# Layer-norm residual sum and scaled rows kept in PSUM, with the square sums split by half row and some of the warm-up matmuls moved to another bank

A Trainium2 kernel in raw Bass, reviewed for correctness before it was run.

## The reference

~~~python
import math
import jax, jax.numpy as jnp
from jax import lax
import numpy as np
D_MODEL = 1024
BATCH = 1
SEQ = 256
DEPTH = 2
CHUNK = 64
D_MIX = D_MODEL
D_LRU = D_MIX // 2
LRU_BLOCKS = 8
LRU_BLOCK = D_LRU // LRU_BLOCKS
CONV_WIDTH = 4
LRU_C = 8.0
D_ATTN = D_MIX - D_LRU
HEAD_DIM = 64
N_Q_HEADS = D_ATTN // HEAD_DIM
N_KV_HEADS = 2
Q_PER_KV = N_Q_HEADS // N_KV_HEADS
D_KV = N_KV_HEADS * HEAD_DIM
WINDOW = 128
WINDOW_CHUNKS = WINDOW // CHUNK
BAND = WINDOW_CHUNKS * CHUNK
ROT_DIM = HEAD_DIM // 4
ROPE_THETA = 500000.0
MASK_VALUE = -1e30
OFF_GATE = D_LRU
OFF_Q = 2 * D_LRU
OFF_K = OFF_Q + D_ATTN
OFF_V = OFF_K + D_KV
D_IN = OFF_V + D_KV
D_FF = 2816
N_EXPERTS = 8
TOP_K = 2
D_FF_EXPERT = 2816
MOE_BLOCK = 256
N_DENSE = (DEPTH + 1) // 2
N_MOE = DEPTH // 2
DEEPNORM_ALPHA = (2 * DEPTH) ** 0.25
DEEPNORM_BETA = (8 * DEPTH) ** -0.25
LN_EPS = 1e-5
kernel_name = 'hybrid_rglru_swa_moe_deepnorm'
F32 = jnp.float32
def layer_norm(x, g, b):
    xf = x.astype(F32)
    mu = jnp.mean(xf, axis=-1, keepdims=True)
    var = jnp.mean(jnp.square(xf - mu), axis=-1, keepdims=True)
    return ((xf - mu) * lax.rsqrt(var + LN_EPS) * g.astype(F32) + b.astype(F32)).astype(x.dtype)
def causal_depthwise_conv(u, w, b):
    y = lax.conv_general_dilated(u, w[:, None, :].astype(u.dtype), window_strides=(1,),
                                 padding=[(CONV_WIDTH - 1, 0)],
                                 dimension_numbers=('NWC', 'WIO', 'NWC'),
                                 feature_group_count=u.shape[-1])
    return y + b.astype(u.dtype)
def rg_lru(u, wa, ba, wx, bx, lam):
    B, S, _ = u.shape
    uf = u.astype(F32)
    ub = uf.reshape(B, S, LRU_BLOCKS, LRU_BLOCK)
    r = jax.nn.sigmoid(jnp.einsum('bshi,hij->bshj', ub, wa.astype(F32)).reshape(B, S, D_LRU) + ba.astype(F32))
    i = jax.nn.sigmoid(jnp.einsum('bshi,hij->bshj', ub, wx.astype(F32)).reshape(B, S, D_LRU) + bx.astype(F32))
    log_a = -LRU_C * r * jax.nn.softplus(-lam.astype(F32))
    a = jnp.exp(log_a)
    b = jnp.sqrt(-jnp.expm1(2.0 * log_a)) * (i * uf)
    def combine(c1, c2):
        a1, b1 = c1
        a2, b2 = c2
        return a1 * a2, a2 * b1 + b2
    _, h = lax.associative_scan(combine, (a, b), axis=1)
    return h.astype(u.dtype)
def rope_partial(t, cos, sin):
    half = ROT_DIM // 2
    c = cos[None, :, None, :].astype(t.dtype)
    s = sin[None, :, None, :].astype(t.dtype)
    t1 = t[..., :half]
    t2 = t[..., half:ROT_DIM]
    return jnp.concatenate([t1 * c - t2 * s, t2 * c + t1 * s, t[..., ROT_DIM:]], axis=-1)
def chunk_window_attention(q, k, v, sink):
    B, S = q.shape[:2]
    nc = S // CHUNK
    qc = q.reshape(B, nc, CHUNK, N_KV_HEADS, Q_PER_KV, HEAD_DIM)
    def band(t):
        t = t.reshape(B, nc, CHUNK, N_KV_HEADS, HEAD_DIM)
        tp = jnp.pad(t, ((0, 0), (WINDOW_CHUNKS - 1, 0), (0, 0), (0, 0), (0, 0)))
        return jnp.concatenate([tp[:, j:j + nc] for j in range(WINDOW_CHUNKS)], axis=2)
    kb = band(k)
    vb = band(v)
    scores = jnp.einsum('bcqgrd,bckgd->bcgrqk', qc, kb).astype(F32) * (1.0 / math.sqrt(HEAD_DIM))
    key_chunk = (jnp.arange(nc)[:, None] - (WINDOW_CHUNKS - 1)
                 + (jnp.arange(BAND) // CHUNK)[None, :])
    valid = (key_chunk >= 0)[None, :, None, None, None, :]
    scores = jnp.where(valid, scores, MASK_VALUE)
    sk = sink.astype(F32).reshape(1, 1, N_KV_HEADS, Q_PER_KV, 1, 1)
    m = jnp.maximum(jnp.max(scores, axis=-1, keepdims=True), sk)
    p = jnp.exp(scores - m)
    p = p / (jnp.sum(p, axis=-1, keepdims=True) + jnp.exp(sk - m))
    out = jnp.einsum('bcgrqk,bckgd->bcqgrd', p.astype(v.dtype), vb)
    return out.reshape(B, S, N_Q_HEADS * HEAD_DIM)
def hybrid_mixer(x, w_in, conv_w, conv_b, wa, ba, wx, bx, lam, sink, w_out, cos, sin):
    B, S, _ = x.shape
    proj = x @ w_in
    u = proj[..., :OFF_GATE]
    gate = proj[..., OFF_GATE:OFF_Q]
    q = proj[..., OFF_Q:OFF_K].reshape(B, S, N_Q_HEADS, HEAD_DIM)
    k = proj[..., OFF_K:OFF_V].reshape(B, S, N_KV_HEADS, HEAD_DIM)
    v = proj[..., OFF_V:].reshape(B, S, N_KV_HEADS, HEAD_DIM)
    y_lru = jax.nn.gelu(gate) * rg_lru(causal_depthwise_conv(u, conv_w, conv_b), wa, ba, wx, bx, lam)
    y_attn = chunk_window_attention(rope_partial(q, cos, sin), rope_partial(k, cos, sin), v, sink)
    return jnp.concatenate([y_lru, y_attn], axis=-1) @ w_out
def swiglu(x, wg, wu, wd):
    return (jax.nn.silu(x @ wg) * (x @ wu)) @ wd
def moe_swiglu(x, router_w, router_b, wg, wu, wd):
    B, S, D = x.shape
    n_tok = B * S
    n_assign = n_tok * TOP_K
    n_blocks = n_assign // MOE_BLOCK + N_EXPERTS
    n_rows = n_blocks * MOE_BLOCK
    xt = x.reshape(n_tok, D)
    logits = xt.astype(F32) @ router_w.astype(F32) + router_b.astype(F32)
    top_logit, top_idx = lax.top_k(logits, TOP_K)
    top_w = jax.nn.softmax(top_logit, axis=-1)
    e_flat = top_idx.reshape(-1)
    tok_flat = jnp.arange(n_assign, dtype=jnp.int32) // TOP_K
    w_flat = top_w.reshape(-1)
    order = jnp.argsort(e_flat)
    e_sorted = e_flat[order]
    tok_sorted = tok_flat[order]
    w_sorted = w_flat[order]
    counts = jnp.sum(jax.nn.one_hot(e_flat, N_EXPERTS, dtype=jnp.int32), axis=0)
    starts = jnp.cumsum(counts) - counts
    padded = (counts + MOE_BLOCK - 1) // MOE_BLOCK * MOE_BLOCK
    pstarts = jnp.cumsum(padded) - padded
    pends = pstarts + padded
    dest = pstarts[e_sorted] + jnp.arange(n_assign, dtype=jnp.int32) - starts[e_sorted]
    row_tok = jnp.zeros((n_rows,), jnp.int32).at[dest].set(tok_sorted)
    row_w = jnp.zeros((n_rows,), F32).at[dest].set(w_sorted)
    block_start = jnp.arange(n_blocks, dtype=jnp.int32) * MOE_BLOCK
    block_e = jnp.minimum(jnp.sum(block_start[:, None] >= pends[None, :], axis=1), N_EXPERTS - 1)
    def expert_block(args):
        tok, w, e = args
        xb = xt[tok]
        h = jax.nn.silu(xb @ wg[e]) * (xb @ wu[e])
        return (h @ wd[e]).astype(F32) * w[:, None]
    y = lax.map(expert_block, (row_tok.reshape(n_blocks, MOE_BLOCK),
                               row_w.reshape(n_blocks, MOE_BLOCK), block_e))
    out = jnp.zeros((n_tok, D), F32).at[row_tok].add(y.reshape(n_rows, D))
    return out.astype(x.dtype).reshape(B, S, D)
def setup_inputs(seed: int = 0) -> dict:
    key = jax.random.key(seed)
    ks = jax.random.split(key, 24)
    def nrm(k, shape, scale):
        return jax.random.normal(k, shape, F32) * scale
    x = nrm(ks[0], (BATCH, SEQ, D_MODEL), 1.0)
    ln1_g = 1.0 + nrm(ks[1], (DEPTH, D_MODEL), 0.02)
    ln1_b = nrm(ks[2], (DEPTH, D_MODEL), 0.02)
    w_in = nrm(ks[3], (DEPTH, D_MODEL, D_IN), D_MODEL ** -0.5)
    w_in = w_in.at[..., OFF_V:].multiply(DEEPNORM_BETA)
    conv_w = nrm(ks[4], (DEPTH, CONV_WIDTH, D_LRU), CONV_WIDTH ** -0.5)
    conv_b = nrm(ks[5], (DEPTH, D_LRU), 0.02)
    lru_wa = nrm(ks[6], (DEPTH, LRU_BLOCKS, LRU_BLOCK, LRU_BLOCK), LRU_BLOCK ** -0.5)
    lru_ba = nrm(ks[7], (DEPTH, D_LRU), 0.02)
    lru_wx = nrm(ks[8], (DEPTH, LRU_BLOCKS, LRU_BLOCK, LRU_BLOCK), LRU_BLOCK ** -0.5)
    lru_bx = nrm(ks[9], (DEPTH, D_LRU), 0.02)
    a_c = jax.random.uniform(ks[10], (DEPTH, D_LRU), F32, 0.9, 0.999)
    sig = a_c ** (1.0 / LRU_C)
    lru_lambda = jnp.log(sig) - jnp.log1p(-sig)
    attn_sink = nrm(ks[11], (DEPTH, N_Q_HEADS), 0.5)
    w_out = nrm(ks[12], (DEPTH, D_MIX, D_MODEL), D_MIX ** -0.5 * DEEPNORM_BETA)
    ln2_g = 1.0 + nrm(ks[13], (DEPTH, D_MODEL), 0.02)
    ln2_b = nrm(ks[14], (DEPTH, D_MODEL), 0.02)
    ffn_w_gate = nrm(ks[15], (N_DENSE, D_MODEL, D_FF), D_MODEL ** -0.5)
    ffn_w_up = nrm(ks[16], (N_DENSE, D_MODEL, D_FF), D_MODEL ** -0.5)
    ffn_w_down = nrm(ks[17], (N_DENSE, D_FF, D_MODEL), D_FF ** -0.5 * DEEPNORM_BETA)
    router_w = nrm(ks[18], (N_MOE, D_MODEL, N_EXPERTS), D_MODEL ** -0.5)
    router_b = nrm(ks[19], (N_MOE, N_EXPERTS), 0.01)
    exp_w_gate = nrm(ks[20], (N_MOE, N_EXPERTS, D_MODEL, D_FF_EXPERT), D_MODEL ** -0.5)
    exp_w_up = nrm(ks[21], (N_MOE, N_EXPERTS, D_MODEL, D_FF_EXPERT), D_MODEL ** -0.5)
    exp_w_down = nrm(ks[22], (N_MOE, N_EXPERTS, D_FF_EXPERT, D_MODEL), D_FF_EXPERT ** -0.5 * DEEPNORM_BETA)
    return {'x': x, 'ln1_g': ln1_g, 'ln1_b': ln1_b, 'w_in': w_in, 'conv_w': conv_w, 'conv_b': conv_b,
            'lru_wa': lru_wa, 'lru_ba': lru_ba, 'lru_wx': lru_wx, 'lru_bx': lru_bx, 'lru_lambda': lru_lambda,
            'attn_sink': attn_sink, 'w_out': w_out, 'ln2_g': ln2_g, 'ln2_b': ln2_b,
            'ffn_w_gate': ffn_w_gate, 'ffn_w_up': ffn_w_up, 'ffn_w_down': ffn_w_down,
            'router_w': router_w, 'router_b': router_b,
            'exp_w_gate': exp_w_gate, 'exp_w_up': exp_w_up, 'exp_w_down': exp_w_down}
def reference(x, ln1_g, ln1_b, w_in, conv_w, conv_b, lru_wa, lru_ba, lru_wx, lru_bx, lru_lambda,
              attn_sink, w_out, ln2_g, ln2_b, ffn_w_gate, ffn_w_up, ffn_w_down,
              router_w, router_b, exp_w_gate, exp_w_up, exp_w_down):
    S = x.shape[1]
    pos = jnp.arange(S, dtype=F32)
    inv_freq = ROPE_THETA ** (-jnp.arange(0, ROT_DIM, 2, dtype=F32) / ROT_DIM)
    ang = pos[:, None] * inv_freq[None, :]
    cos = jnp.cos(ang)
    sin = jnp.sin(ang)
    for l in range(DEPTH):
        mix = hybrid_mixer(x, w_in[l], conv_w[l], conv_b[l], lru_wa[l], lru_ba[l], lru_wx[l], lru_bx[l],
                           lru_lambda[l], attn_sink[l], w_out[l], cos, sin)
        x = layer_norm(DEEPNORM_ALPHA * x + mix, ln1_g[l], ln1_b[l])
        if l % 2 == 0:
            j = l // 2
            ffn = swiglu(x, ffn_w_gate[j], ffn_w_up[j], ffn_w_down[j])
        else:
            j = l // 2
            ffn = moe_swiglu(x, router_w[j], router_b[j], exp_w_gate[j], exp_w_up[j], exp_w_down[j])
        x = layer_norm(DEEPNORM_ALPHA * x + ffn, ln2_g[l], ln2_b[l])
    return x
_drawn_inputs = setup_inputs
def setup_inputs(seed=0):
    import zlib
    import numpy as np
    out = dict(_drawn_inputs(seed))
    spreads = {}
    factors = {'lru_ba': 34.864, 'lru_bx': 39.525, 'attn_sink': 29.456, 'router_b': 8.0}
    for name, (base, spread) in spreads.items():
        noise = np.random.default_rng([zlib.crc32(name.encode()), seed]).standard_normal(out[name].shape)
        drawn = base * np.exp(spread * noise) if base else spread * noise
        out[name] = __import__('jax').numpy.asarray(drawn.astype(out[name].dtype))
    for name, factor in factors.items():
        out[name] = (out[name] * factor).astype(out[name].dtype)
    return out
~~~

## The kernel before

This version passed the check below.

Parts that the change does not touch are left out, as marked.

~~~python
from contextlib import ExitStack
import numpy as np
import concourse.bass as bass
from concourse import mybir
F32 = mybir.dt.float32
F32R = mybir.dt.float32r
I32 = mybir.dt.int32
U32 = mybir.dt.uint32
ALU = mybir.AluOpType
ACT = mybir.ActivationFunctionType
AX = mybir.AxisListType.X
P = 128
T = 256
NT = T // P
D = 1024
KT = D // P
DEPTH = 2
DLRU = 512
CT = DLRU // P
TAPS = 4
HD = 64
NH = 8
NKV = 2
CH = 64
ROT = 16
F = 2816
FC = 256
NCH = F // FC
NE = 8
ALPHA = float((2 * DEPTH) ** 0.25)
EPS = 1e-5
BIG = 1.0e6
PW = 2048
RING = 11
SPLIT = 3
HW = PW // 2
MIXP = 11
FFP = 3 * NCH
STREAM = 2 * MIXP + FFP
NPIECE = STREAM + NE * FFP
FFORDER = [("A", 0), ("B", 0)]
# ... lines 42 to 44 left out
STEP = {kc: i for i, kc in enumerate(FFORDER)}
H_AT = {STEP[("B", c)] + 1: c for c in range(NCH)}
T_AFTER = {(STEP[("A", 1)] if c == 0 else STEP[("D", c - 1)]): c for c in range(NCH - 1)}
HT_AT = {i + 1: c for i, c in T_AFTER.items()}
T_MID = STEP[("D", NCH - 2)]
SCAT_AFTER = {3: 0, 9: 1}
ACC_AT = {4: (0, 0), 7: (0, 1), 10: (1, 0), 13: (1, 1)}
ST_AFTER = 10
ST_AT = 11
S_AT = 14
GATHER_AFTER = {17: 0, 20: 1}
XG_AT = FFP - 1
WIDE = 128
NARROW = 64
CLASSES = "WNWNWNWN"
NJ = len(CLASSES)
EXTRA = 8
FIRST = NE - 1
FIRST_S_AT = 22
FIRST_GATHER_AFTER = {25: 0, 28: 1}
NTAB = NJ + EXTRA + 1
# ... lines 66 to 68 left out
WARM = {"start": 8, "mixer": 2, "dense": 12, "last_mixer": 18, "tile": 20, "split": 9, "rank": 10, "slots": 5}
POOL_PIECES = (MIXP + 1, MIXP + FFP + 1)
CHANW = TAPS * CT + 4 * CT
PARW = CHANW + 2 * NH
class Steps:
    def __init__(self, eng, sem):
        self.eng, self.sem, self.base, self.k = eng, sem, 0, 0
    def link(self, ins):
        self.mark(ins)
        self.settle()
    def mark(self, ins):
        self.k += 1
        ins.then_inc(self.sem, 1)
    def settle(self):
        self.eng.wait_ge(self.sem, self.base + self.k)
def build(nc, W, x_d, par_d, wbd_d, gb_d, cst_d, rt_d, out_d):
    with ExitStack() as ctx:
        def sb(name, shape, dt=F32):
            return ctx.enter_context(nc.sbuf_tensor(name, shape, dt))
        def sem(name):
            return ctx.enter_context(nc.semaphore(name))
# ... lines 90 to 93 left out
        with nc.sbuf_tensor("ah", [P, KT * T], F32R) as ah:
            pass
        xgh = sb("xgh", [P, KT, P], F32R)
        xg = sb("xg", [P, KT, NARROW])
        hT = sb("hT", [P, 2, 2 * P])
        al = sb("al", [P, KT * T], F32R)
        hth = sb("hth", [P, NT, FC], F32R)
        htl = sb("htl", [P, NT, FC], F32R)
        ident = sb("ident", [P, P])
        par = sb("par", [P, DEPTH, PARW])
        cs = sb("cs", [P, NT, 2, ROT])
        nsp = sb("nsp", [P, 5, DEPTH, CT])
        sm = sb("sm", [P, 4, 16])
        bnst = sb("bnst", [P, NT, 2, 6])
        mv = sb("mv", [P, NT, 2])
        rstd = sb("rstd", [P, NT])
        eps = sb("eps", [P, 1])
        extra_i = sb("extra_i", [P, 1], I32)
        jobs_i = sb("jobs_i", [P, NTAB], I32)
        junk = sb("junk", [P, 9])
        with nc.sbuf_tensor("scr", [P, 10384], F32) as scr:
            pass
        rtab = sb("rtab", [P, 3 * P + KT * NE + NE])
        msc = sb("msc", [P, 272])
        S = sb("S", [P, NT, P], F32R)
        ST = sb("ST", [P, NT, P], F32R)
        he = sb("he", [P, FC])
        yh = sb("yh", [P, D], F32R)
        yl = sb("yl", [P, D], F32R)
        tabs = sb("tabs", [P, 688])
        xnh = sb("xnh", [P, NT, D], F32R)
        xnl = sb("xnl", [P, NT, D], F32R)
# ... lines 126 to 128 left out
        xgl = al[:, 0:KT * P].rearrange("p (k s) -> p k s", k=KT)
        def region(first, n, pat=None, **kw):
            r = scr[:, first:first + n]
            return r.rearrange(pat, **kw) if pat else r
        wbd = region(0, 1024, pat="p (g c n) -> p g c n", g=2, c=CT)
        avec = region(0, 1024, pat="p (c t) -> p c t", c=CT)
        up = region(1024, 1040, pat="p (c t) -> p c t", c=CT)
        tmp = region(1024, 1024, pat="p (c t) -> p c t", c=CT)
        uc = region(2064, 1024, pat="p (c t) -> p c t", c=CT)
        ri = region(3088, 2048, pat="p (g c t) -> p g c t", g=2, c=CT)
        pt = region(3088, 2048, pat="p (b r q) -> p b r q", b=4, r=4)
        gel = region(5136, 1024, pat="p (c t) -> p c t", c=CT)
        qkv = region(6160, 1536, pat="p (t n) -> p t n", t=NT)
        kd = region(7696, 512, pat="p (t g n) -> p t g n", t=NT, g=NKV)
        pr = region(6160, 2048, pat="p (b r k) -> p b r k", b=4, r=4)
        sq = region(3088, D)
        z = region(8208, D)
        gb = region(6160, 2048, pat="p (a n) -> p a n", a=2)
        qT = region(8208, 1024, pat="p (r t) -> p r t", r=4)
        ropa = region(8208, 320, pat="p (t h n) -> p t h n", t=NT, h=10)
        ropb = region(8528, 320, pat="p (t h n) -> p t h n", t=NT, h=10)
        kT = region(9232, 640, pat="p (g t) -> p g t", g=NKV)
        vo = region(9872, 256, pat="p (t n) -> p t n", t=NT)
        ve = region(10128, 256, pat="p (t n) -> p t n", t=NT)
        hs = region(0, NT * FC, pat="p (t n) -> p t n", t=NT)
        tri = rtab[:, 0:P]
        ones = rtab[:, P:2 * P]
        iota = rtab[:, 2 * P:3 * P]
        rw = rtab[:, 3 * P:3 * P + KT * NE]
        rb = rtab[:, 3 * P + KT * NE:]
        rw2 = hth[:, 0, 0:KT * 2 * NE].rearrange("p (k a e) -> p k a e", k=KT, a=2)
        def small(first, n, pat=None, **kw):
            r = msc[:, first:first + n]
            return r.rearrange(pat, **kw) if pat else r
        lgs = he
        lg = small(0, 16, "p (t e) -> p t e", t=NT)
# ... lines 165 to 192 left out
        bank = ctx.enter_context(nc.psum_tensor("bank", [P, 8, 512], F32))
# ... lines 194 to 219 left out
        qT_ps = sem("qT_ps")
        qT_sb = sem("qT_sb")
        at_rdy = sem("at_rdy")
        v_rdy = sem("v_rdy")
        sq_rdy = sem("sq_rdy")
        ylru_rdy = sem("ylru_rdy")
        yh_rdy = sem("yh_rdy")
        yl_rdy = sem("yl_rdy")
        s_ps = sem("s_ps")
        s_max = sem("s_max")
        s_exp = sem("s_exp")
        es_rdy = sem("es_rdy")
        y_ps = sem("y_ps")
        mean_rdy = sem("mean_rdy")
        ss_rdy = sem("ss_rdy")
        eps_rdy = sem("eps_rdy")
        rw_h = sem("rw_h")
        rw_l = sem("rw_l")
        yh_sb = sem("yh_sb")
        xn_h = sem("xn_h")
        xn_l = sem("xn_l")
        acc0_rdy = sem("acc0_rdy")
        p_rdy = sem("p_rdy")
        pt_ps = sem("pt_ps")
        pt_sb = sem("pt_sb")
        o_ps = sem("o_ps")
        acc_done = sem("acc_done")
        wc_rdy = sem("wc_rdy")
        ysc_rdy = sem("ysc_rdy")
        acc1_rdy = sem("acc1_rdy")
        rs_rdy = sem("rs_rdy")
# ... lines 251 to 290 left out
        SB = (0, 1, 7, 6)
        LB = (7, 1, 0, 6)
# ... lines 293 to 295 left out
        def _(sp):
# ... lines 297 to 305 left out
            for m in range(NJ * FFP):
# ... lines 307 to 319 left out
                if i == 0:
                    if J == 1:
                        sp.wait_ge(tab_rdy, 2)
                    base = sp.value_load(jobs_i[0:1, J:J + 1], min_val=0, max_val=(NE - 1) * FFP)
                sp.dma_start(raw[:, s, :], W[bass.ds(base + (STREAM + i), 1)].rearrange("a p n -> (a p) n")
                             ).then_inc(raw_in[s], 16)
            extra = sp.value_load(extra_i[0:1, 0:1], min_val=0, max_val=EXTRA)
            with sp.If(extra > 0):
                with sp.Fori(0, extra) as x_:
                    base = sp.value_load(jobs_i[0:1, bass.ds(x_ + NJ, 1)], min_val=0, max_val=(NE - 1) * FFP)
                    for i in range(FFP):
                        s = i % RING
# ... lines 332 to 344 left out
        def _(pool):
# ... lines 346 to 354 left out
            def job_tables():
# ... lines 356 to 358 left out
                G = nc.gpsimd
# ... lines 360 to 412 left out
                for t in range(NT):
# ... lines 414 to 416 left out
                    if t == NT - 1:
                        ins.then_inc(tab_rdy, 1)
                    else:
                        link(ins)
# ... lines 421 to 424 left out
                for t in range(NT):
# ... lines 426 to 428 left out
                    if t == NT - 1:
                        ins.then_inc(tab_rdy, 1)
                    else:
                        link(ins)
            for l in range(DEPTH):
# ... lines 434 to 439 left out
                pool.wait_ge(pt_ps, 4 * (l + 1))
                pool.dma_start(gb.rearrange("p a n -> p (a n)"), gb_d[2 * l]).then_inc(gb_in, 16)
                if l == 0:
                    low(POOL_PIECES[0])
                pool.wait_ge(x_rdy, 2 * NT * (2 * l + 1))
                if l == 0:
                    pool.dma_start(gb.rearrange("p a n -> p (a n)"), gb_d[1]).then_inc(gb_in, 16)
                    low(POOL_PIECES[1])
                else:
# ... lines 449 to 452 left out
                    for n in range(2):
                        pool.wait_ge(acc_done, 1)
                        pool.wait_ge(ysc_rdy, n + 1)
                        sl = acc[:, 1, n * 512:(n + 1) * 512]
                        nc.gpsimd.tensor_tensor(sl, sl, ysc[:, n * 512:(n + 1) * 512], ALU.add).then_inc(acc1_rdy, 1)
                    for n in range(2):
                        pool.wait_ge(xs_rdy, n + 1)
                        sl = acc[:, 0, n * 512:(n + 1) * 512]
                        nc.gpsimd.tensor_tensor(sl, sl, gbx[:, 1, n * 512:(n + 1) * 512], ALU.add).then_inc(xb_rdy, 1)
        @block.tensor
        def _(pe):
            def piece(p, h=1):
                if p in POOL_PIECES:
                    pe.wait_ge(pool_lo, 2 * POOL_PIECES.index(p) + h + 1)
                else:
                    pe.wait_ge(lo_rdy, 2 * p + h + 1)
            def transpose_x(ph, t):
                for g in range(2):
                    if ph == 0:
                        pe.wait_ge(x_in[t], 16)
                        pe.wait_ge(ident_in, 16)
                    else:
                        pe.wait_ge(x_rdy, 2 * (NT * (ph - 1) + t) + g + 1)
                    for k in range(4):
                        last = nc.tensor.transpose(bank[:, xbank(t, g), k * P:(k + 1) * P],
                                                   x[:, t, (4 * g + k) * P:(4 * g + k + 1) * P], ident[:])
                    last.then_inc(xT_ps, 1)
            def keep_warm(n, b, src=ah[:, 4 * T:4 * T + 512]):
                for _ in range(n):
                    nc.tensor.matmul(bank[:, b, :], src[:, 0:P], src, start=True, stop=True)
            def split_ready(ph, t, g):
                pe.wait_ge(xTl_rdy, 4 * ph + 2 * t + g + 1)
            def three(out, sh, sl, mh, ml, first, last):
                nc.tensor.matmul(out, sh, mh, start=first, stop=False, skip_group_check=True)
                nc.tensor.matmul(out, sh, ml, start=False, stop=False, skip_group_check=True)
                return nc.tensor.matmul(out, sl, mh, start=False, stop=last, skip_group_check=True)
            def mixer(l):
                p0 = l * (MIXP + FFP)
# ... lines 491 to 512 left out
                        if t == NT - 1 and k % 4 == 3:
                            last.then_inc(used, 1)
                def gates(cp):
                    pe.wait_ge(wbd_in, 16 * (l + 1))
                    pe.wait_ge(uc_rdy, CT * l + 2 * cp + 2)
                    for g in range(2):
                        b = cp if g == 0 else 7 - cp
                        for c in range(2):
                            last = nc.tensor.matmul(bank[:, b, c * T:(c + 1) * T], wbd[:, g, 2 * cp + c, :],
                                                    uc[:, 2 * cp + c, :], start=True, stop=True)
                        last.then_inc(gate_ps, 1)
                if l == 0:
                    pe.wait_ge(warm_rdy, 1)
                    keep_warm(WARM["start"], 6)
                else:
                    keep_warm(WARM["dense"], 6)
                transpose_x(2 * l, 0)
                if l == 0:
                    transpose_x(0, 1)
                rows(p0, 2, 0, True)
                if l:
                    transpose_x(2 * l, 1)
                rows(p0, 2, 1, True)
                channels(p0 + 1, 0)
                channels(p0 + 2, 1)
                def heads(j):
                    return lambda t, k: (xTh[:, 2 * j + k, t * P:(t + 1) * P], xTl[:, 2 * j + k, t * P:(t + 1) * P])
                for t in range(NT):
                    rows(p0 + 3, 3, t)
                gates(0)
                for t in range(NT):
# ... lines 544 to 608 left out
            def down_half(p, act_t, last_piece, t, n, frees, signals):
                for k in range(2):
                    piece(p, k)
                    sh, sl = act_t(t, k)
                    at = slice(k * HW + n * 512, k * HW + (n + 1) * 512)
                    last = three(bank[:, 2 + 2 * t + n, :], sh, sl, whi[:, p % SPLIT, at], wlo[:, p % SPLIT, at],
                                 False, last_piece and k == 1)
                    if frees:
# ... lines 617 to 625 left out
            def downmm(slot, k, parts, st, en, t):
                sh, sl = parts
                wh = whi[:, slot, k * HW:(k + 1) * HW]
                wl = wlo[:, slot, k * HW:(k + 1) * HW]
# ... lines 630 to 635 left out
                for n in range(2):
                    last = nc.tensor.matmul(bank[:, 2 + 2 * t + n, :], sl, wh[:, n * 512:(n + 1) * 512], start=False,
                                            stop=en, skip_group_check=True)
                return last
# ... lines 640 to 650 left out
            def dense():
                def gate_up_tile(i, half, t):
                    for k in range(4):
                        if k % 2 == 0:
                            piece(MIXP + i, k // 2)
                        last = gate_up((MIXP + i) % SPLIT, half, k, xTh, xTl, t, t)
                        if i == 1 and t == 0:
                            if k == 1:
                                transpose_x(1, 1)
                            if k == 3:
                                last.then_inc(gu0_ps, 1)
                        if t == NT - 1 and k % 2:
                            last.then_inc(used, 1)
                def turn_h(c):
                    pe.wait_ge(h_rdy, NT * (c + 1))
                    if c:
                        pe.wait_ge(hTl_rdy, c)
                    transpose_h(lambda t, k: hs[:, t, k * P:(k + 1) * P], NT)
                keep_warm(WARM["mixer"], 6)
                for t in range(NT):
                    if t == 0:
                        transpose_x(1, t)
                    for half in range(2):
                        split_ready(1, t, half)
                        gate_up_tile(half, half, t)
                for i, (kind, c) in enumerate(FFORDER[:T_MID]):
                    if i < 2:
                        continue
                    for t in range(NT):
                        if kind == "D":
                            if t == 0:
                                pe.wait_ge(hTl_rdy, c + 1)
                            hh, hl = hbuf[c % 2]
                            down(MIXP + i, lambda t, k: (hh[:, t, k * P:(k + 1) * P], hl[:, t, k * P:(k + 1) * P]),
# ... lines 685 to 801 left out
                        if kind == "D" and h == 0:
                            if c == 0:
                                pe.wait_ge(yl_sb, J)
                            pe.wait_ge(hT_sb, n * NCH + (c + 1))
                        if kind != "D" and c == 0 and h == 0:
                            pe.wait_ge(xga_sb if kind == "A" else xgb_sb, n + 1)
                        last = narrow_piece(kind, c, slot, h)
                        if h:
                            last.then_inc(freed, 1)
                        if i == T_MID and h == 0:
                            turn_h(NCH - 1)
                    if i in T_AFTER:
                        turn_h(T_AFTER[i])
                    between(i, J, False, wide_before, wide_after, False)
            def router():
                keep_warm(WARM["last_mixer"], 6)
                transpose_x(3, 0)
                keep_warm(WARM["tile"], 6, htl[:, :, :].rearrange("p t n -> p (t n)"))
                transpose_x(3, 1)
                keep_warm(WARM["split"], 3, htl[:, :, :].rearrange("p t n -> p (t n)"))
                split_ready(3, 1, 1)
                pe.wait_ge(rw_l, 1)
                for k in range(KT):
                    nc.tensor.matmul(bank[0:2 * NE, 2, 0:T], rw2[:, k].rearrange("p a e -> p (a e)"), xTh[:, k, :],
                                     start=k == 0, stop=False, skip_group_check=True)
                    last = nc.tensor.matmul(bank[0:NE, 2, 0:T], rw2[:, k, 0, :], xTl[:, k, :], start=False,
                                            stop=k == KT - 1, skip_group_check=True)
                last.then_inc(lgT_ps, 1)
                pe.wait_ge(lgT_sb, 1)
                for t in range(NT):
                    nc.tensor.transpose(bank[:, 3, 3 * NE + 2 * t * NE:3 * NE + 2 * (t + 1) * NE],
                                        lgs[0:2 * NE, t * P:(t + 1) * P], ident[0:2 * NE, 0:2 * NE]).then_inc(lg_ps, 1)
                keep_warm(WARM["rank"], 4)
                pe.wait_ge(mk_rdy, 1)
                nc.tensor.matmul(bank[:, 3, 0:NE], tri, mk[:, 0, :], start=True, stop=True)
# ... lines 837 to 839 left out
                nc.tensor.matmul(bank[:, 3, 2 * NE:3 * NE], ones, mk[:, 1, :], start=False,
                                 stop=True).then_inc(pos_ps, 1)
                keep_warm(WARM["slots"], 4)
            mixer(0)
            dense()
            mixer(1)
            router()
            pe.wait_ge(S_rdy, 1)
# ... lines 848 to 868 left out
        def _(act):
# ... lines 870 to 877 left out
                                     ACT.Copy).then_inc(hi_rdy, 1)
            def hi(p):
                for h in range(2):
                    hi_half(p, h)
            def split_x(ph, t):
                for g in range(2):
                    act.wait_ge(xT_ps, 4 * ph + 2 * t + g + 1)
                    nc.scalar.activation(xTh[:, 4 * g:4 * g + 4, t * P:(t + 1) * P],
                                         bank[:, xbank(t, g), :].rearrange("p (k t) -> p k t", k=4),
                                         ACT.Copy).then_inc(xTh_rdy, 1)
            def std(ph, split):
                if ph % 2:
                    nc.scalar.activation(junk[:, ph:ph + 1], ident[:, 0:1], ACT.Sqrt)
                for t in range(NT):
                    act.wait_ge(mean_rdy, NT * ph + t + 1)
                    nc.scalar.activation(sq, x[:, t, :], ACT.Square, bias=mv[:, t, 0:1],
                                         accum_out=mv[:, t, 1:2]).then_inc(ss_rdy, 1)
                    act.wait_ge(ss_rdy, NT * ph + t + 1)
                    if ph == 0:
                        act.wait_ge(eps_rdy, 1)
                    nc.scalar.activation(rstd[:, t:t + 1], mv[:, t, 1:2], ACT.Sqrt, bias=eps[:, 0:1],
                                         scale=1.0 / D).then_inc(std_rdy, 1)
                    if split:
                        split_x(ph + 1, t)
                    if ph == 2:
                        act.wait_ge(x_rdy, 2 * (2 * NT + t + 1))
                        nc.scalar.activation(xnh[:, t, :], x[:, t, :], ACT.Copy).then_inc(xn_h, 1)
            def mixer(l):
                p0 = l * (MIXP + FFP)
                if l == 0:
                    split_x(0, 0)
                    hi_half(0, 0)
                    split_x(0, 1)
                    hi_half(0, 1)
                    hi(1)
                    act.wait_ge(nsp_rdy, 1)
# ... lines 914 to 921 left out
                def sigmoids(cp):
                    for g in range(2):
                        b = cp if g == 0 else 7 - cp
                        act.wait_ge(gate_ps, 4 * l + 2 * cp + g + 1)
                        for c in range(2):
                            o = TAPS * CT + (1 + g) * CT + 2 * cp + c
                            last = nc.scalar.activation(ri[:, g, 2 * cp + c, :], bank[:, b, c * T:(c + 1) * T],
                                                        ACT.Sigmoid, bias=par[:, l, o:o + 1])
                        last.then_inc(sig_rdy, 1)
                rows_out(0, 2, 0)
# ... lines 932 to 946 left out
                last.then_inc(at_rdy, 1)
                nc.scalar.activation(junk[:, 7 + l:8 + l], ident[:, 0:1], ACT.Sqrt)
                def gelu(j):
                    act.wait_ge(used, 2 * (p0 + 6 + j))
# ... lines 951 to 960 left out
                act.wait_ge(v_rdy, l + 1)
                nc.scalar.activation(ri[:, 0], tmp[:], ACT.Sqrt).then_inc(sq_rdy, 1)
                gelu(0)
                act.wait_ge(used, 2 * (p0 + 7))
# ... lines 965 to 971 left out
                for b in range(4):
                    act.wait_ge(s_max, 5 * l + b + 1)
                    for r in range(4):
                        n = 4 * b + r
                        last = nc.scalar.activation(pr[:, b, r, :], bank[:, SB[b], r * P:(r + 1) * P], ACT.Exp,
                                                    bias=sm[:, 1, n:n + 1], scale=0.125, accum_out=sm[:, 2, n:n + 1])
                    last.then_inc(s_exp, 1)
                    if b == 0:
# ... lines 980 to 998 left out
                std(2 * l, True)
            def dense():
                def high_h(c):
                    act.wait_ge(hT_ps, c + 1)
# ... lines 1003 to 1030 left out
            for t in range(NT):
                nc.scalar.activation(acc[:, t, :], x[:, t, :], ACT.Copy, scale=ALPHA).then_inc(acc0_rdy, 1)
            def rows_wide(J, n):
                for b in range(2):
# ... lines 1035 to 1130 left out
            nc.scalar.activation(y32[0:NARROW, 0:512], bank[0:NARROW, 2, :], ACT.Copy).then_inc(yh_last, 1)
            nc.scalar.activation(junk[:, 3:4], ident[:, 0:1], ACT.Sqrt)
            for n in range(2):
                act.wait_ge(sc_ps, extra * 4 + (4 * NJ + n - 1))
# ... lines 1135 to 1137 left out
            act.wait_ge(var_rdy, 1)
            nc.scalar.activation(rstd[:, 0:1], mv[:, 0, 1:2], ACT.Sqrt).then_inc(std_rdy, 1)
            act.wait_ge(rs_rdy, 1)
            for n in range(2):
                act.wait_ge(xc_rdy, n + 1)
                sl = acc[:, 0, n * 512:(n + 1) * 512]
                nc.scalar.activation(sl, sl, ACT.Copy, scale=rstd[:, 0:1]).then_inc(xs_rdy, 1)
            act.wait_ge(var_rdy, 2)
            nc.scalar.activation(rstd[:, 1:2], mv[:, 1, 1:2], ACT.Sqrt).then_inc(std_rdy, 1)
        @block.vector
        def _(dve):
            chain = Steps(dve, dve_step)
            link = chain.link
            V = nc.vector
# ... lines 1152 to 1159 left out
            def lo(p):
                for h in range(2):
                    lo_half(p, h)
            def split_x(ph, t):
                for g in range(2):
                    dve.wait_ge(xTh_rdy, 4 * ph + 2 * t + g + 1)
                    V.tensor_tensor(xTl[:, 4 * g:4 * g + 4, t * P:(t + 1) * P],
                                    bank[:, xbank(t, g), :].rearrange("p (k t) -> p k t", k=4),
                                    xTh[:, 4 * g:4 * g + 4, t * P:(t + 1) * P].bitcast(F32),
                                    ALU.subtract).then_inc(xTl_rdy, 1)
            def low_x(t):
                dve.wait_ge(xn_h, t + 1)
                V.tensor_tensor(xnl[:, t, :], x[:, t, :], xnh[:, t, :].bitcast(F32), ALU.subtract).then_inc(xn_l, 1)
            def norm(ph, last_piece):
                def start(t):
                    for n in range(2):
                        if t == 1 and n == 1:
                            dve.wait_ge(used, 2 * last_piece)
                        else:
                            dve.wait_ge(y_ps, 3 * ph + 2 * t + n + 1)
                        sl = x[:, t, n * 512:(n + 1) * 512]
                        chain.mark(V.scalar_tensor_tensor(sl, sl, ALPHA, bank[:, 2 + 2 * t + n, :], ALU.mult, ALU.add,
                                                          accum_out=bnst[:, t, n, 0:1]))
                    chain.settle()
                    V.tensor_scalar(mv[:, t, 0:1], bnst[:, t, 0, 0:1], bnst[:, t, 1, 0:1], -1.0 / D, ALU.add,
                                    ALU.mult).then_inc(mean_rdy, 1)
                def scale(t):
                    dve.wait_ge(gb_in, 16 * (ph + 1))
                    dve.wait_ge(mean_rdy, NT * ph + t + 1)
                    marks = []
                    for n in range(2):
                        at = slice(n * 512, (n + 1) * 512)
                        chain.mark(V.scalar_tensor_tensor(z[:, at], x[:, t, at], mv[:, t, 0:1], gb[:, 0, at],
                                                          ALU.add, ALU.mult))
                        marks.append(chain.base + chain.k)
                    dve.wait_ge(std_rdy, NT * ph + t + 1)
                    link(V.reciprocal(rstd[:, t:t + 1], rstd[:, t:t + 1]))
                    for n in range(2):
                        at = slice(n * 512, (n + 1) * 512)
                        V.scalar_tensor_tensor(x[:, t, at], z[:, at], rstd[:, t:t + 1], gb[:, 1, at],
                                               ALU.mult, ALU.add).then_inc(x_rdy, 1)
                start(0)
                scale(0)
                start(1)
                if ph < 2:
                    split_x(ph + 1, 0)
                scale(1)
                if ph == 2:
                    split_x(ph + 1, 0)
                split_x(ph + 1, 1)
                if ph == 2:
                    for t in range(NT):
                        low_x(t)
            def last_stats(t):
                for n in range(2):
                    chain.mark(V.bn_stats(bnst[:, t, n, :], acc[:, t, n * 512:(n + 1) * 512]))
                chain.settle()
                link(V.bn_aggr(mv[:, t, :], bnst[:, t].rearrange("p a b -> p (a b)")))
                V.tensor_scalar_add(mv[:, t, 1:2], mv[:, t, 1:2], EPS).then_inc(var_rdy, 1)
            def last_scale(t):
                dve.wait_ge(gb_in, 16 * 4)
                marks = []
                for n in range(2):
                    sl = acc[:, t, n * 512:(n + 1) * 512]
                    chain.mark(V.scalar_tensor_tensor(sl, sl, mv[:, t, 0:1], gbx[:, 0, n * 512:(n + 1) * 512],
                                                      ALU.subtract, ALU.mult))
                    marks.append(chain.base + chain.k)
                dve.wait_ge(std_rdy, NT * 3 + t + 1)
                link(V.reciprocal(rstd[:, t:t + 1], rstd[:, t:t + 1]))
                for n in range(2):
                    sl = acc[:, t, n * 512:(n + 1) * 512]
                    dve.wait_ge(chain.sem, marks[n])
                    V.scalar_tensor_tensor(sl, sl, rstd[:, t:t + 1], gbx[:, 1, n * 512:(n + 1) * 512],
                                           ALU.mult, ALU.add).then_inc(x_rdy, 1)
            def softplus():
# ... lines 1235 to 1243 left out
                link(V.tensor_tensor(s, y, s2, ALU.mult))
                link(V.tensor_tensor(s2, s, s, ALU.mult))
                link(V.tensor_scalar(q, s2, 1.0 / 17.0, 1.0 / 15.0, ALU.mult, ALU.add))
                for n in (13, 11, 9, 7, 5, 3, 1):
                    link(V.tensor_tensor(q, q, s2, ALU.mult))
                    link(V.tensor_scalar(q, q, 1.0 / n, None, ALU.add))
                link(V.tensor_tensor(q, q, s, ALU.mult))
                link(V.tensor_scalar(s, nsp[:, 0], 0.0, 8.0, ALU.max, ALU.mult))
                link(V.scalar_tensor_tensor(q, q, 16.0, s, ALU.mult, ALU.add))
                V.tensor_scalar(nsp[:, 0], q, -1.0, None, ALU.mult).then_inc(nsp_rdy, 1)
            def mixer(l):
                p0 = l * (MIXP + FFP)
                pl = par[:, l, :]
                if l == 0:
                    V.memset(ah[:, 4 * T:4 * T + 512].bitcast(F32), 0.0).then_inc(warm_rdy, 1)
                    V.memset(eps[:], EPS).then_inc(eps_rdy, 1)
                V.memset(up[:, :, 0:TAPS], 0.0).then_inc(dve_step, 1)
                V.memset(kT[:, :, 0:CH], 0.0).then_inc(dve_step, 1)
                V.memset(ve[CH:P, 0, :], 0.0).then_inc(dve_step, 1)
                chain.k += 3
                dve.wait_ge(dve_step, chain.base + chain.k)
                if l == 0:
                    split_x(0, 0)
                    lo_half(0, 0)
                    split_x(0, 1)
                    lo_half(0, 1)
                    lo(1)
                    softplus()
                lo(p0 + 2)
                if l == 0:
                    softplus_series()
                lo(p0 + 3)
                for j in range(2):
                    dve.wait_ge(u_sb, 2 * l + j + 1)
                    for tap in range(TAPS):
                        for c in (2 * j, 2 * j + 1):
# ... lines 1280 to 1285 left out
                            else:
                                dve.wait_ge(chain.sem, chain.base + chain.k - 1)
                                ins = V.scalar_tensor_tensor(uc[:, c, :], src, w, uc[:, c, :], ALU.mult, ALU.add)
                                if tap == TAPS - 1:
                                    ins.then_inc(uc_rdy, 1)
                                    if c % 2 == 0:
                                        dve.wait_ge(chain.sem, chain.base + chain.k)
                                else:
                                    ins.then_inc(chain.sem, 1)
                                    chain.k += 1
                    lo(p0 + 4 + j)
# ... lines 1297 to 1327 left out
                for g in range(2):
# ... lines 1329 to 1332 left out
                    if g:
                        low_y(0)
                    dve.wait_ge(chain.sem, chain.base + chain.k)
                    dve.wait_ge(gelu_rdy, 2 * l + g + 1)
                    V.tensor_tensor(tmp[:, 2 * g:2 * g + 2, :], tmp[:, 2 * g:2 * g + 2, :], gel[:, 2 * g:2 * g + 2, :],
# ... lines 1338 to 1371 left out
                norm(2 * l, p0 + MIXP)
            def dense():
                def low_h(c):
                    dve.wait_ge(hTh_rdy, c + 1)
# ... lines 1376 to 1415 left out
            def tables():
# ... lines 1417 to 1421 left out
                for t in range(NT):
# ... lines 1423 to 1425 left out
                    if t == NT - 1:
                        ins.then_inc(cnt_rdy, 1)
                    else:
                        link(ins)
            def one_hot(places, n):
                for t in range(NT):
                    ins = V.tensor_scalar(S[:, t, 0:n], iota[:, 0:n], places[t], None, ALU.is_equal)
                ins.then_inc(S_rdy, 1)
            def rows_wide(J, n):
                for b in range(2):
# ... lines 1436 to 1442 left out
            def add_up(count, t, n, b, w):
                dve.wait_ge(sc_ps, count)
                sl = acc[:, t, n * 512:(n + 1) * 512]
                V.scalar_tensor_tensor(sl, bank[:, b, :], w, sl, ALU.mult, ALU.add).then_inc(acc_rdy, 1)
            def expert_split(n, i, h):
                q = STREAM + n * FFP + i
# ... lines 1449 to 1532 left out
            LINKS = 2
# ... lines 1534 to 1544 left out
            dve.wait_ge(acc_rdy, extra * 4 + (4 * NJ - 4))
            V.memset(rstd[:], 0.0).then_inc(acc_done, 1)
            dve.wait_ge(freed, extra * FFP + NJ // 2 * FFP)
            V.tensor_copy(y32[0:NARROW, 512:D], bank[NARROW:2 * NARROW, 2, :]).then_inc(y_tail, 1)
# ... lines 1549 to 1554 left out
            for n in range(2):
# ... lines 1556 to 1558 left out
                if n == 0:
                    dve.wait_ge(std_rdy, 3 * NT + 1)
                    V.reciprocal(rstd[:, 0:1], rstd[:, 0:1]).then_inc(rs_rdy, 1)
            dve.wait_ge(acc1_rdy, NT)
            last_stats(1)
            last_scale(1)
def pack_weights(v):
    W = np.empty((NPIECE, P, PW), np.float32)
    at = 0
    def ff(wg, wu, wd, at):
        g = wg.reshape(2, 4, P, NCH, FC)
        u = wu.reshape(2, 4, P, NCH, FC)
# ... lines 1571 to 1596 left out
def kernel(**inputs):
# ... lines 1598 to 1600 left out
    W = pack_weights(v)
# ... lines 1602 to 1637 left out
    aps = [nc.dram_tensor(k, a.shape, F32, kind="ExternalInput").ap() for k, a in arrays.items()]
    out = nc.dram_tensor("out_d", (NT, P, D), F32, kind="ExternalOutput").ap()
# ... lines 1640 to 1643 left out
~~~

## The change

The residual sum `ALPHA * x + y` now stays in the PSUM bank where the projection left `y`, instead of going back to `x` in SBUF. ScalarE squares each half row straight from PSUM while VectorE scales the other half, so the two engines work on different banks. The centred, gain-scaled row goes to banks 6 and 7 for the first token tile and to banks 2 and 3 for the second. Epsilon is folded into a small per-tile column in `ss`, and three of the warm-up calls (`dense`, `mixer` and `last_mixer`) move from bank 6 to bank 0.

~~~diff
--- before.py
+++ after.py
@@ -106,9 +106,9 @@
         sm = sb("sm", [P, 4, 16])
         bnst = sb("bnst", [P, NT, 2, 6])
         mv = sb("mv", [P, NT, 2])
         rstd = sb("rstd", [P, NT])
-        eps = sb("eps", [P, 1])
+        ss = sb("ss", [P, NT, 3])
         extra_i = sb("extra_i", [P, 1], I32)
         jobs_i = sb("jobs_i", [P, NTAB], I32)
         junk = sb("junk", [P, 9])
         with nc.sbuf_tensor("scr", [P, 10384], F32) as scr:
@@ -140,10 +140,9 @@
         gel = region(5136, 1024, pat="p (c t) -> p c t", c=CT)
         qkv = region(6160, 1536, pat="p (t n) -> p t n", t=NT)
         kd = region(7696, 512, pat="p (t g n) -> p t g n", t=NT, g=NKV)
         pr = region(6160, 2048, pat="p (b r k) -> p b r k", b=4, r=4)
-        sq = region(3088, D)
-        z = region(8208, D)
+        sq = region(3088, 1024, pat="p (a d) -> p a d", a=2)
         gb = region(6160, 2048, pat="p (a n) -> p a n", a=2)
         qT = region(8208, 1024, pat="p (r t) -> p r t", r=4)
         ropa = region(8208, 320, pat="p (t h n) -> p t h n", t=NT, h=10)
         ropb = region(8528, 320, pat="p (t h n) -> p t h n", t=NT, h=10)
@@ -231,9 +230,10 @@
         es_rdy = sem("es_rdy")
         y_ps = sem("y_ps")
         mean_rdy = sem("mean_rdy")
         ss_rdy = sem("ss_rdy")
-        eps_rdy = sem("eps_rdy")
+        z_rdy = sem("z_rdy")
+        ve_rdy = sem("ve_rdy")
         rw_h = sem("rw_h")
         rw_l = sem("rw_l")
         yh_sb = sem("yh_sb")
         xn_h = sem("xn_h")
@@ -524,9 +524,9 @@
                 if l == 0:
                     pe.wait_ge(warm_rdy, 1)
                     keep_warm(WARM["start"], 6)
                 else:
-                    keep_warm(WARM["dense"], 6)
+                    keep_warm(WARM["dense"], 0)
                 transpose_x(2 * l, 0)
                 if l == 0:
                     transpose_x(0, 1)
                 rows(p0, 2, 0, True)
@@ -665,9 +665,9 @@
                     pe.wait_ge(h_rdy, NT * (c + 1))
                     if c:
                         pe.wait_ge(hTl_rdy, c)
                     transpose_h(lambda t, k: hs[:, t, k * P:(k + 1) * P], NT)
-                keep_warm(WARM["mixer"], 6)
+                keep_warm(WARM["mixer"], 0)
                 for t in range(NT):
                     if t == 0:
                         transpose_x(1, t)
                     for half in range(2):
@@ -813,9 +813,9 @@
                     if i in T_AFTER:
                         turn_h(T_AFTER[i])
                     between(i, J, False, wide_before, wide_after, False)
             def router():
-                keep_warm(WARM["last_mixer"], 6)
+                keep_warm(WARM["last_mixer"], 0)
                 transpose_x(3, 0)
                 keep_warm(WARM["tile"], 6, htl[:, :, :].rearrange("p t n -> p (t n)"))
                 transpose_x(3, 1)
                 keep_warm(WARM["split"], 3, htl[:, :, :].rearrange("p t n -> p (t n)"))
@@ -889,14 +889,16 @@
                 if ph % 2:
                     nc.scalar.activation(junk[:, ph:ph + 1], ident[:, 0:1], ACT.Sqrt)
                 for t in range(NT):
                     act.wait_ge(mean_rdy, NT * ph + t + 1)
-                    nc.scalar.activation(sq, x[:, t, :], ACT.Square, bias=mv[:, t, 0:1],
-                                         accum_out=mv[:, t, 1:2]).then_inc(ss_rdy, 1)
-                    act.wait_ge(ss_rdy, NT * ph + t + 1)
-                    if ph == 0:
-                        act.wait_ge(eps_rdy, 1)
-                    nc.scalar.activation(rstd[:, t:t + 1], mv[:, t, 1:2], ACT.Sqrt, bias=eps[:, 0:1],
+                    for n in (1, 0):
+                        if n == 0:
+                            act.wait_ge(z_rdy, NT * ph + t + 1)
+                        nc.scalar.activation(sq[:, n], bank[:, 2 + 2 * t + n, :], ACT.Square, bias=mv[:, t, 0:1],
+                                             accum_out=ss[:, t, n:n + 1]).then_inc(ss_rdy, 1)
+                    act.wait_ge(ss_rdy, 2 * (NT * ph + t + 1))
+                    act.wait_ge(ve_rdy, NT * ph + t + 1)
+                    nc.scalar.activation(rstd[:, t:t + 1], ss[:, t, 0:1], ACT.Sqrt, bias=ss[:, t, 2:3],
                                          scale=1.0 / D).then_inc(std_rdy, 1)
                     if split:
                         split_x(ph + 1, t)
                     if ph == 2:
@@ -1176,28 +1178,32 @@
                         if t == 1 and n == 1:
                             dve.wait_ge(used, 2 * last_piece)
                         else:
                             dve.wait_ge(y_ps, 3 * ph + 2 * t + n + 1)
-                        sl = x[:, t, n * 512:(n + 1) * 512]
-                        chain.mark(V.scalar_tensor_tensor(sl, sl, ALPHA, bank[:, 2 + 2 * t + n, :], ALU.mult, ALU.add,
+                        y = bank[:, 2 + 2 * t + n, :]
+                        chain.mark(V.scalar_tensor_tensor(y, x[:, t, n * 512:(n + 1) * 512], ALPHA, y, ALU.mult, ALU.add,
                                                           accum_out=bnst[:, t, n, 0:1]))
                     chain.settle()
                     V.tensor_scalar(mv[:, t, 0:1], bnst[:, t, 0, 0:1], bnst[:, t, 1, 0:1], -1.0 / D, ALU.add,
                                     ALU.mult).then_inc(mean_rdy, 1)
                 def scale(t):
                     dve.wait_ge(gb_in, 16 * (ph + 1))
                     dve.wait_ge(mean_rdy, NT * ph + t + 1)
-                    marks = []
+                    zb = 2 if t else 6
                     for n in range(2):
-                        at = slice(n * 512, (n + 1) * 512)
-                        chain.mark(V.scalar_tensor_tensor(z[:, at], x[:, t, at], mv[:, t, 0:1], gb[:, 0, at],
-                                                          ALU.add, ALU.mult))
-                        marks.append(chain.base + chain.k)
+                        ins = V.scalar_tensor_tensor(bank[:, zb + n, :], bank[:, 2 + 2 * t + n, :], mv[:, t, 0:1],
+                                                     gb[:, 0, n * 512:(n + 1) * 512], ALU.add, ALU.mult)
+                        if n == 0:
+                            ins.then_inc(z_rdy, 1)
+                            dve.wait_ge(ss_rdy, 2 * (NT * ph + t) + 1)
+                            V.tensor_scalar(ss[:, t, 2:3], ss[:, t, 1:2], 1.0 / D, EPS, ALU.mult, ALU.add).then_inc(ve_rdy, 1)
+                        else:
+                            chain.mark(ins)
                     dve.wait_ge(std_rdy, NT * ph + t + 1)
                     link(V.reciprocal(rstd[:, t:t + 1], rstd[:, t:t + 1]))
                     for n in range(2):
                         at = slice(n * 512, (n + 1) * 512)
-                        V.scalar_tensor_tensor(x[:, t, at], z[:, at], rstd[:, t:t + 1], gb[:, 1, at],
+                        V.scalar_tensor_tensor(x[:, t, at], bank[:, zb + n, :], rstd[:, t:t + 1], gb[:, 1, at],
                                                ALU.mult, ALU.add).then_inc(x_rdy, 1)
                 start(0)
                 scale(0)
                 start(1)
@@ -1255,9 +1261,8 @@
                 p0 = l * (MIXP + FFP)
                 pl = par[:, l, :]
                 if l == 0:
                     V.memset(ah[:, 4 * T:4 * T + 512].bitcast(F32), 0.0).then_inc(warm_rdy, 1)
-                    V.memset(eps[:], EPS).then_inc(eps_rdy, 1)
                 V.memset(up[:, :, 0:TAPS], 0.0).then_inc(dve_step, 1)
                 V.memset(kT[:, :, 0:CH], 0.0).then_inc(dve_step, 1)
                 V.memset(ve[CH:P, 0, :], 0.0).then_inc(dve_step, 1)
                 chain.k += 3
~~~

## The check

The check is the build for the chip, then a run in the instruction-level simulator with its race detector on. The run must end, and the outputs must be finite and agree with the reference within bounds. The ways it can end:

A. it passes
B. a data race: two accesses to the same memory (SBUF, PSUM or DRAM) that nothing orders, a PSUM bank conflict among them
C. a semaphore race: a wait that different increments can meet, or an increment or clear that is not ordered with a wait and can change what the wait sees
D. deadlock or hang: instructions wait on each other for ever, whether the build finds the cycle, the simulator stops, or the run times out
E. NaN or inf turns up in an output or on the way
F. wrong values: finite, but they differ from the reference by more than the check allows
G. a read of memory that was never written or still holds another tile's data, or an access out of bounds
H. the build refuses the kernel: no space, an operand or instruction that the hardware rules do not allow, or a check of the builder such as low-precision accumulation
I. the chip stops the program with an error

## The review, before the run

**Bank lifetimes across the norm (most risk).** Before the change, banks 2 to 5 were free once `start(1)` had moved the sums into `x`. Now `scale(1)` reads banks 4 and 5, writes banks 2 and 3 (`zb = 2 if t else 6`) and reads them back for the final `x` write. Whatever PE may write to banks 2 to 5 before `x_rdy` of tile 1 therefore matters.

- **norm(0), into dense.** PE runs `gate_up(..., t, t)`, apparently into bank `t`. That is bank 0 for tile 0, so there is no clash.
- **norm(2), into router.** `transpose_x(3, 1)` waits for `x_rdy` 11 and 12 before `keep_warm(WARM["split"], 3, ...)`. Banks 2 and 3 have been read by then. `keep_warm(WARM["tile"], 6, ...)` follows the wait for `x_rdy` 10, after the last reads of banks 6 and 7. Safe.
- **norm(1), into mixer(1).** PE runs `transpose_x(2, 0)`, then `rows(p0, 2, 0, True)`, and only then `transpose_x(2, 1)`. The second argument of `rows` reads as a bank: `rows(p0 + 3, 3, t)` and ScalarE's `rows_out(0, 2, 0)` fit (piece, bank) and (piece, bank, column block).
  - Tile 0's rows appear to wait only for the piece and for `split_ready(2, 0, g)`, that is `xTl_rdy` 9 and 10.
  - VectorE gives those in `split_x(ph + 1, 0)`, which for `ph < 2` comes before `scale(1)`.
  - PE may then write bank 2 while VectorE writes z of tile 1 into bank 2 and reads it back. The first wait that would order them, `x_rdy` 7, is in `transpose_x(2, 1)`, after the rows.
  - The old code was safe because bank 2 was last read in `start(0)`.
  - The Trainium skill's PSUM page says that two engines on one bank and quadrant collide and nothing arbitrates. Here the bytes overlap too.

This is the place that deserves the least trust. The body of `rows` is not shown, so the bank number is an inference.

**z of tile 0 in banks 6 and 7.** The gates' pattern `b = cp if g == 0 else 7 - cp` suggests `xbank` is 0, 7, 1, 6. The transpose into bank 7 would be g=1, which waits for the second `x_rdy`, issued by the instruction that reads bank 7. Earlier attention or hT users of these banks feed the matmuls behind `y_ps`.

**Warm-up in bank 0.** PE has already waited for the data evacuated from bank 0 (`h_rdy`, or the attention outputs). The following transpose is on the same engine. Safe.

**ScalarE against VectorE.** ScalarE squares n=1 first, in bank 3 or 5, while VectorE reads bank 2 or 4. ScalarE takes n=0 after `z_rdy`. VectorE takes n=1 after `ss_rdy >= 2*(NT*ph+t)+1`. The halves stay apart. Tile 1's write to bank 2 follows `std_rdy` of tile 0, so ScalarE is finished there.

**Counts.** `ss_rdy` gets 2 per tile, and `z_rdy` and `ve_rdy` get 1 per tile. The waits `2*(NT*ph+t+1)` and `NT*ph+t+1` match over ph 0 to 2. Each has one producing engine.

**Deadlock.** ScalarE now needs `z_rdy` from `scale(1)`, which follows `split_x(ph+1, 0)` on VectorE, and that needs ScalarE's own split. With `split` true, ScalarE splits tile 0 before it squares tile 1, so there is no cycle. The call for ph 1 is not shown; false there would hang.

**Same-engine order.** z of n=0 does not mark `chain`, but z_rdy, the square and `std_rdy` order it before its read. z of n=1 is marked and settled by `link`.

**Operand rules.** Each VectorE instruction has one PSUM tensor input, as the skill's PSUM page requires, and fp32 output.

**Numerics and memory.** ss0/D + (ss1/D + EPS) is the variance plus epsilon. `sq` covers the same 1024 columns as before. Every `ss` column is written before it is read, and no use of `eps` remains in the shown code.

Chances: A 17%, B 70%, C 1%, D 4%, E 1%, F 4%, G 1%, H 1%, I 1%.

Forecast: B

## The result

The version failed with a data race.

~~~text
PsumBankConflict: PSUM bank conflict (core 0): PE WRITE(bank) and the earlier DVE WRITE(bank) both use PSUM bank 2, partitions 0-31, and nothing orders them: the earlier instruction is DVE instruction #263 and engine PE is only synchronized with DVE instructions through #261. Two engines may not access one 2048-byte PSUM bank within the same 32-partition quadrant at the same time, reads included and whether or not their bytes overlap (here partitions 0-127 on DVE and 0-127 on PE): the bank is one single-ported RAM per partition and the hardware does not arbitrate. On trn2 the NEFF runs to completion and NRT reports TRAINIUM_NC_ERROR_TYPE_PSUM_COLLISION (NRT_EXEC_COMPLETED_WITH_ERR, code 1004), a colliding read can return corrupted data and a colliding Activation or DVE write is mostly dropped; measured for every pairing of a PE write, an Activation read or write and a DVE read or write in one block, clean across quadrants and across banks. Order the two with a semaphore wait, or put them on different banks. (neuron-cc's scheduler fences such pairs, in a pass concourse does not run; Tile serializes the accesses to each PSUM bank.)
Prior Instruction I-11641 : DVE TensorScalarPtr wait:S[mean_rdy]>=4 out=[dt.float32@bank_set+1024:[[4096, 128], [1, 512]]] in=[dt.float32@bank_set+2048:[[4096, 128], [1, 512]], dt.float32@mv_set+2:[[4, 128], [1, 1]], dt.float32@scr_set+6160:[[10384, 128], [1, 512]]] op0=AluOpType.add reverse0=False op1=AluOpType.mult reverse1=False apply_transpose=False is_tensor_scalar_addr=False is_scalar_tensor_tensor=True is_tensor_tensor_scan=False negate_second_output=False  update:S[z_rdy]++1
Current Instruction I-4437 :  PE Matmult wait:S[lo_rdy]>=89 out=[dt.float32@bank_set+1024:[[4096, 128], [1, 256]]] in=[dt.float32r@whi_set+4096:[[6144, 128], [1, 256]], dt.float32r@ah_set:[[2048, 128], [1, 128]]] start_tensor_calc=True stop_tensor_calc=False tile_size=(128, 128) tile_position=(0, 0) 
~~~

## The repair

A later version passed the same check. Against the failing version:

~~~diff
--- before.py
+++ after.py
@@ -810,19 +810,19 @@
                             last.then_inc(freed, 1)
                         if i == T_MID and h == 0:
                             turn_h(NCH - 1)
                     if i in T_AFTER:
                         turn_h(T_AFTER[i])
                     between(i, J, False, wide_before, wide_after, False)
             def router():
                 keep_warm(WARM["last_mixer"], 0)
                 transpose_x(3, 0)
-                keep_warm(WARM["tile"], 6, htl[:, :, :].rearrange("p t n -> p (t n)"))
+                keep_warm(WARM["tile"], 3, htl[:, :, :].rearrange("p t n -> p (t n)"))
                 transpose_x(3, 1)
                 keep_warm(WARM["split"], 3, htl[:, :, :].rearrange("p t n -> p (t n)"))
                 split_ready(3, 1, 1)
                 pe.wait_ge(rw_l, 1)
                 for k in range(KT):
                     nc.tensor.matmul(bank[0:2 * NE, 2, 0:T], rw2[:, k].rearrange("p a e -> p (a e)"), xTh[:, k, :],
                                      start=k == 0, stop=False, skip_group_check=True)
                     last = nc.tensor.matmul(bank[0:NE, 2, 0:T], rw2[:, k, 0, :], xTl[:, k, :], start=False,
                                             stop=k == KT - 1, skip_group_check=True)
@@ -1182,19 +1182,19 @@
                         y = bank[:, 2 + 2 * t + n, :]
                         chain.mark(V.scalar_tensor_tensor(y, x[:, t, n * 512:(n + 1) * 512], ALPHA, y, ALU.mult, ALU.add,
                                                           accum_out=bnst[:, t, n, 0:1]))
                     chain.settle()
                     V.tensor_scalar(mv[:, t, 0:1], bnst[:, t, 0, 0:1], bnst[:, t, 1, 0:1], -1.0 / D, ALU.add,
                                     ALU.mult).then_inc(mean_rdy, 1)
                 def scale(t):
                     dve.wait_ge(gb_in, 16 * (ph + 1))
                     dve.wait_ge(mean_rdy, NT * ph + t + 1)
-                    zb = 2 if t else 6
+                    zb = 6
                     for n in range(2):
                         ins = V.scalar_tensor_tensor(bank[:, zb + n, :], bank[:, 2 + 2 * t + n, :], mv[:, t, 0:1],
                                                      gb[:, 0, n * 512:(n + 1) * 512], ALU.add, ALU.mult)
                         if n == 0:
                             ins.then_inc(z_rdy, 1)
                             dve.wait_ge(ss_rdy, 2 * (NT * ph + t) + 1)
                             V.tensor_scalar(ss[:, t, 2:3], ss[:, t, 1:2], 1.0 / D, EPS, ALU.mult, ALU.add).then_inc(ve_rdy, 1)
                         else:
                             chain.mark(ins)
~~~

## Which parts matter

Each of these was run through the same check:

- only the part of the repair at lines 819 to 819 (from `keep_warm(WARM["tile"], 6, htl[:, :, :].rearrange("p t n -> p (t n)"))`) of the failing version: failed with a data race, as before
- only the part of the repair at lines 1191 to 1191 (from `zb = 2 if t else 6`) of the failing version: failed with a data race ("PsumBankConflict: PSUM bank conflict (core 0): DVE WRITE(bank) and the earlier PE WRITE(bank) both use PSUM bank 6, partitions 0-31, and nothing orders them: the earlier instruction is PE instruction #2000 and engine DVE is only synchronized with PE instructions through #1954. Two engines may not access one 2048-byte PSUM bank within the same 32-partition quadrant at the same time, reads included and whether or not their bytes overlap (here partitions 0-127 on PE and 0-127 on DVE): the bank is one single-ported RAM per partition and the hardware does not")

## Why

**The fault.** `zb = 2 if t else 6` puts the scaled row of tile 1 into banks 2 and 3. At the hand-over from `norm(1)` to `mixer(1)`, nothing holds PE off bank 2 until VectorE has written and read that row.

**Placing the two instructions.**
- The DVE instruction waits for `mean_rdy>=4`. In `scale` that is `NT * ph + t + 1` with ph = 1 and t = 1. It reads at offset 2048, which is bank 4, writes at offset 1024, which is bank 2, and increments `z_rdy`. It is the n = 0 pass of `scale(1)` in `norm(1)`.
- The PE matmul waits for `lo_rdy>=89`. `piece` waits for `2 * p + h + 1`, so p = 44 and h = 0. For l = 1, `p0 = l * (MIXP + FFP)` is 11 + 33 = 44. The weight offset 4096 is slot 44 % 3 = 2. This is the first projection piece of `mixer(1)`, issued by `rows(p0, 2, 0, True)`.

**Why nothing orders them.** PE runs `transpose_x(2 * l, 0)`, which waits for `x_rdy` 5 and 6, then tile 0's rows, and only then `transpose_x(2 * l, 1)`. The waits of that second transpose, `x_rdy` 7 and 8, are the first shown to cover tile 1.

VectorE runs `start(1)`, then `split_x(ph + 1, 0)` because `ph < 2`, then `scale(1)`. The split is what tile 0's matmuls need, and it comes before the z write. If waits are not counted as instructions, #261 is the split's first group, #262 its second and #263 the z write, which fits "only synchronized with DVE instructions through #261". That count is an inference, as the body of `rows` is not printed.

Before the change, tile 1's z went to the SBUF region `z`. Bank 2's last use was then `start(0)`, which precedes the split on VectorE, so the same PE order was safe.

**The repair.** `zb = 6` removes the reported conflict. Tile 1's z no longer touches banks 2 and 3. What remains in bank 2 is tile 0's sum, its square and its z read, and all of these come before the split that PE waits for. This is a cure for that conflict: the unordered sharing of bank 2 is gone and the check is not bypassed.

The router line cures the second conflict, which `zb = 6` itself opens. The `WARM["tile"]` matmuls run between the transposes of tiles 0 and 1. In `norm(2)` they are ordered only after `x_rdy` 10, so in bank 6 they would meet tile 1's z. Bank 3 is free by then, because tile 0's last read of it precedes `x_rdy` 10.

**What the runs decide.** The router line alone still failed with a data race, as before. The `zb` line alone failed on bank 6, with an unordered PE write against a DVE write. Both together passed. So both lines are needed. That the router line was harmless in the failing version follows from the code, where tile 1's z was not in bank 6; no run shows it.

**Not settled.** The bank 6 message is printed without its instructions. Naming the tile warm-up rests on the pass that followed once that line was moved.

## On a chip

Yes, it could do harm: the Trainium skill's PSUM page says that the hardware does not arbitrate such accesses, that the run ends with status 1004 and that a colliding VectorE write is mostly dropped. Even with no access in the same cycle, by the code the matmul may overwrite columns 0 to 255 of z before VectorE reads them back into `x`, or the z write may land on the projection's partial sum. No chip run is shown.

## The review in hindsight

The forecast was right, and so was the place. The deciding step compared the two engine orders at the hand-over: "VectorE gives those in `split_x(ph + 1, 0)`, which for `ph < 2` comes before `scale(1)`", set against PE's rows for tile 0 coming before `transpose_x(2, 1)`. The bank number was marked as an inference, and the tool's message confirmed bank 2.

One side guess does not hold up: "suggests `xbank` is 0, 7, 1, 6", with tile 0's g = 1 transpose in bank 7. In the repaired `norm(2)`, `scale(1)` writes z to bank 7 before `split_x(ph + 1, 0)` reads tile 0's transposes. If that transpose sat in bank 7, the split would subtract from z instead, yet the repaired version passed. The guess was drawn from the banks of `gates`, a different function. It did not affect the forecast.

## What to carry to other kernels

When an intermediate moves from SBUF into a PSUM bank that used to be free at that point, list every access that another engine makes to that bank, PE's writes first, and check which semaphore wait orders each one before the intermediate's write or after its last read. A wait on an earlier product of the same engine, here the split of tile 0, does not cover work that engine does afterwards. Check each bank at every hand-over between phases, because the order can be safe in one phase and open in the next. When a repair picks another bank, repeat the search there, warm-up matmuls included: moving z to bank 6 alone only moved the conflict.
